# A change to a kernel

A Trainium2 kernel in raw Bass. Each change is traced through the code before it is run; then its result is given, and at the end why.

## The inputs

From the reference program:

~~~python
D_MODEL = 1024
BATCH = 1
SEQ = 512
DEPTH = 1
D_MIX = D_MODEL
HEAD_SIZE = 64
RWKV_DIM = D_MIX // 2
RWKV_HEADS = RWKV_DIM // HEAD_SIZE
POOL_DIM = D_MIX - RWKV_DIM
POOL_WINDOWS = (2, 4, 8, 16)
POOL_GROUPS = len(POOL_WINDOWS)
POOL_GROUP_DIM = POOL_DIM // POOL_GROUPS
DECAY_LORA = max(32, int(round(1.8 * D_MODEL ** 0.5 / 32)) * 32)
AAA_LORA = max(32, int(round(1.8 * D_MODEL ** 0.5 / 32)) * 32)
GATE_LORA = max(32, int(round(0.6 * D_MODEL ** 0.8 / 32)) * 32)
N_DIR = 2
RWKV_IN = 3 * RWKV_DIM + N_DIR * DECAY_LORA + N_DIR * AAA_LORA + GATE_LORA
D_IN = RWKV_IN + POOL_DIM
RWKV_SPLITS = (RWKV_DIM, 2 * RWKV_DIM, 3 * RWKV_DIM,
               3 * RWKV_DIM + N_DIR * DECAY_LORA,
               3 * RWKV_DIM + N_DIR * DECAY_LORA + N_DIR * AAA_LORA)
GN_EPS = 64e-5
RMS_EPS = 1e-5
N_KEYS = 128
N_EXPERTS = N_KEYS * N_KEYS
PEER_HEADS = 8
PEER_TOPK = 16
PEER_QDIM = 256
PEER_KHALF = PEER_QDIM // 2
PEER_BLOCK = 128
DEPTH_2 = 2
CHUNK = 64
def setup_inputs(seed=0):
    out = dict(first_inputs(seed))
    for name, value in second_inputs(seed + 1).items():
        if name != "x":
            out[name + "_2"] = value
    return out
def setup_inputs(seed=0):
    import zlib
    import numpy as np
    out = dict(_drawn_inputs(seed))
    spreads = {}
    factors = {'mem_norm_2': 8.0,
     'gla_gate_b_2': 3.506,
     'gla_out_norm_2': 13.565,
     'mem_qk_norm_2': 8.0,
     'conv_b_2': 2.848}
    for name, (base, spread) in spreads.items():
        noise = np.random.default_rng([zlib.crc32(name.encode()), seed]).standard_normal(out[name].shape)
        drawn = base * np.exp(spread * noise) if base else spread * noise
        out[name] = __import__('jax').numpy.asarray(drawn.astype(out[name].dtype))
    for name, factor in factors.items():
        out[name] = (out[name] * factor).astype(out[name].dtype)
    return out
~~~

## The kernel

This version passes the check below. Parts that the changes do not touch are left out, as marked.

~~~python
from contextlib import ExitStack, contextmanager
import concourse.bass as bass
from concourse import mybir
F32 = mybir.dt.float32
BF16 = mybir.dt.bfloat16
U32 = mybir.dt.uint32
I32 = mybir.dt.int32
ALU = mybir.AluOpType
ACT = mybir.ActivationFunctionType
AX = mybir.AxisListType.X
P = 128
S = 512
ST = S // P
# ... lines 14 to 35 left out
GH = 4
GK = 96
GV = 192
GC = 64
# ... lines 40 to 67 left out
def col(c, name, at=0, n=1, parts=P):
    first = COLUMN_AT[name] + at
    return c.cols[0:parts, first:first + n]
# ... lines 71 to 75 left out
        made = c.semaphore(nc, "const_made")
# ... lines 77 to 116 left out
def norm(nc, c, name, src, dst, gain, eps, tiles=DT, n=S, refined=False, parts=None):
    with ExitStack() as ctx:
        sq = ctx.enter_context(nc.sbuf_tensor(f"{name}_sq", [P, tiles, n], F32))
        rms = ctx.enter_context(nc.sbuf_tensor(f"{name}_rms", [P, n], F32))
        inv = ctx.enter_context(nc.sbuf_tensor(f"{name}_inv", [P, n], F32))
# ... lines 122 to 127 left out
        squared = c.semaphore(nc, f"{name}_squared")
        scaled = c.semaphore(nc, f"{name}_scaled")
        scaled_sq = c.semaphore(nc, f"{name}_pool_squared")
        summed = c.semaphore(nc, f"{name}_summed")
        rooted = c.semaphore(nc, f"{name}_rooted")
# ... lines 133 to 188 left out
    def __init__(self, nc, c, ctx, name, w, per_piece, pieces, turn, width=P, raw=None):
# ... lines 190 to 219 left out
    def products(self, pe, i, b, out, x_high, x_low, rows=lambda k: P, ready=None):
# ... lines 221 to 237 left out
def project_split(nc, c, name, w, dst, tiles, m=P, scale=1.0, slots=2):
# ... lines 239 to 286 left out
        half = DT // 2
# ... lines 288 to 391 left out
    steps = 2 * FT // slots
    at = COLUMN_AT[conv]
# ... lines 394 to 476 left out
def tile3(a, i):
    return a[:, bass.ds(i, 1), :].rearrange("p a t -> p (a t)")
def mixer_in(nc, c, w, p_t, keep):
    slots = 4
    steps = IN_TILES // slots
# ... lines 482 to 546 left out
        sq = ctx.enter_context(nc.sbuf_tensor("gates_sq", [P, 2, S], F32))
# ... lines 548 to 550 left out
        inv = ctx.enter_context(nc.sbuf_tensor("gates_inv", [P, RT, S], F32))
# ... lines 552 to 555 left out
        squared = c.semaphore(nc, "gates_squared")
        summed = c.semaphore(nc, "gates_summed")
        rooted = c.semaphore(nc, "gates_rooted")
# ... lines 559 to 680 left out
        sums = ctx.enter_context(nc.sbuf_tensor("pool_sums", [P, 2, width], F32))
        pooled = ctx.enter_context(nc.sbuf_tensor("pool_pooled", [P, 4, S], F32))
        w = ctx.enter_context(nc.sbuf_tensor("pool_w", [P, 4, P], F32))
        per = ctx.enter_context(nc.sbuf_tensor("pool_inv_count", [P, 4, S], F32))
# ... lines 685 to 689 left out
        ready = c.semaphore(nc, "pool_ready")
# ... lines 691 to 737 left out
        sq = ctx.enter_context(nc.sbuf_tensor("gn_sq", [P, RT, S], F32))
        rms = ctx.enter_context(nc.sbuf_tensor("gn_rms", [P, RT, S], F32))
        log = ctx.enter_context(nc.sbuf_tensor("gn_log", [P, RT, S], F32))
# ... lines 741 to 744 left out
        summed = c.semaphore(nc, "gn_summed")
        centred = c.semaphore(nc, "gn_centred")
        squared = c.semaphore(nc, "gn_squared")
        spread = c.semaphore(nc, "gn_spread")
        rooted = c.semaphore(nc, "gn_rooted")
        chain = c.semaphore(nc, "gn_chain")
        logged = c.semaphore(nc, "gn_logged")
# ... lines 752 to 797 left out
class Steps:
    def __init__(self, sem, names, start=0):
        self.sem, self.names, self.next, self.start = sem, names, 0, start
    def begin(self, engine):
        engine.sem_inc(self.sem, self.start)
    def ends(self, instruction, name):
        assert self.names[self.next % len(self.names)] == name, (self.names[self.next % len(self.names)], name)
        self.next += 1
        return instruction.then_inc(self.sem, 1)
    def wait(self, engine, turn, name):
        engine.wait_ge(self.sem, turn * len(self.names) + self.names.index(name) + 1 + self.start)
    def wait_before(self, engine, turn):
        engine.wait_ge(self.sem, turn * len(self.names) + self.start)
# ... lines 811 to 817 left out
        def sb(name, shape):
            return ctx.enter_context(nc.sbuf_tensor(f"scan_{name}", shape, F32))
        def two(name, shape):
            return [sb(f"{name}{d}", shape) for d in range(2)]
        def sem(name):
            return c.semaphore(nc, f"scan_{name}")
        restart = sb("restart", [P, S])
# ... lines 825 to 838 left out
        state = sb("state", [P, 2, P])
# ... lines 840 to 860 left out
        pe_s = [Steps(sem(f"products_done{d}"), pe_names) for d in range(2)]
        dve_s = [Steps(sem(f"vector_done{d}"), dve_names) for d in range(2)]
        act_s = [Steps(sem(f"scalar_done{d}"), act_names) for d in range(2)]
        pool_s = [Steps(sem(f"pool_done{d}"), pool_names) for d in range(2)]
# ... lines 865 to 867 left out
        nothing = lambda at: None
# ... lines 869 to 1162 left out
    tiles = 2 * HEADS
    with ExitStack() as ctx:
        weights = SplitWeights(nc, c, ctx, "wq_w", wq, DT, 1, slots)
        keys = ctx.enter_context(nc.sbuf_tensor("wq_keys", [P, slots, KEYS], F32))
# ... lines 1167 to 1195 left out
                def score(s):
                    pe.wait_ge(loaded[s], i * 16 + 16)
                    pe.wait_ge(q_ready, i * slots + s + 1)
                    pe.wait_ge(kept, i * slots + s + 1)
                    for t in range(ST):
                        mm = nc.tensor.matmul(pk[s][:, t, :], q[:, s, t * P:(t + 1) * P], keys[:, s, :], start=True, stop=True)
                    mm.then_inc(scored, 1)
# ... lines 1203 to 1226 left out
        half = 2 * HEADS
        def sb(name, shape, dt=F32):
            return ctx.enter_context(nc.sbuf_tensor(f"topk_{name}", shape, dt))
        self.nc, self.scores, self.idx, self.gate = nc, scores, idx, gate
# ... lines 1231 to 1262 left out
        rows = found.shape[1]
# ... lines 1264 to 1292 left out
        both = best[:, :, :].rearrange("p (h a) k -> p h a k", a=2)
# ... lines 1294 to 1321 left out
    def raise_(self, act, t):
        act.wait_ge(self.tops, t + 1)
        self.nc.scalar.activation(self.shifted[:, :, :], self.shifted[:, :, :], ACT.Exp).then_inc(self.exps, 1)
# ... lines 1325 to 1333 left out
        def sb(name, shape):
            return ctx.enter_context(nc.sbuf_tensor(f"mem_{name}", shape, F32))
        mem = sb("x", [P, DT, MEM])
        sq = sb("sq", [P, DT, MEM])
        log = sb("log", [P, MEM])
        inv = sb("inv", [P, MEM])
        eps = sb("eps", [P, 1])
# ... lines 1341 to 1355 left out
        pe_s = Steps(c.semaphore(nc, "mem_products_done"), ["sum", "k0", "v0", "k1", "v1", "len0", "len1"])
        act_s = Steps(c.semaphore(nc, "mem_scalar_done"), ["sq", "log", "inv", "scaled0", "scaled1", "key_sq0", "key0", "v0", "key_sq1", "key1", "v1"]
                      + ["key_log0", "key_inv0", "key_log1", "key_inv1", "gain0", "gain1"])
        pool_s = Steps(c.semaphore(nc, "mem_pool_done"), ["eps", "unit", "key0", "key1"])
# ... lines 1360 to 1457 left out
        def sb(name, shape, dt=F32):
            return ctx.enter_context(nc.sbuf_tensor(f"eu_{name}", shape, dt))
        def sem(name):
            return c.semaphore(nc, f"eu_{name}")
# ... lines 1462 to 1467 left out
        rows = [topk.scores[:, 0, n * 8:(n + 1) * 8, :].rearrange("p a k -> p (a k)") for n in range(2)]
# ... lines 1469 to 1477 left out
        left = sb("left", [P, P])
# ... lines 1479 to 1502 left out
        turned = sem("turned")
# ... lines 1504 to 1727 left out
def experts_second(nc, c, v, act_d, g_d, idx, dots, gate):
    ahead = SLOTS - 1
    oct_ = BODY
    chunks = DENSE // CHUNK
    with ExitStack() as ctx:
        def sb(name, shape, dt=F32):
            return ctx.enter_context(nc.sbuf_tensor(f"ev_{name}", shape, dt))
        def sem(name):
            return c.semaphore(nc, f"ev_{name}")
# ... lines 1737 to 1743 left out
        rows = sb("rows", [P, 4, D])
# ... lines 1745 to 1756 left out
        made = sem("made")
# ... lines 1758 to 1892 left out
def head_norm(nc, c, name, x, gains, n=S):
    tiles = len(gains)
    with ExitStack() as ctx:
        sq = ctx.enter_context(nc.sbuf_tensor(f"{name}_sq", [P, 2, n], F32))
        log = ctx.enter_context(nc.sbuf_tensor(f"{name}_log", [P, 2, n], F32))
        inv = ctx.enter_context(nc.sbuf_tensor(f"{name}_inv", [P, 2, n], F32))
        gain = ctx.enter_context(nc.sbuf_tensor(f"{name}_gain", [P, tiles], F32))
        ps = [ctx.enter_context(nc.psum_tensor(f"{name}_ps{s}", [P, 512], F32)) for s in range(2)]
        squared = c.semaphore(nc, f"{name}_squared")
        summed = c.semaphore(nc, f"{name}_summed")
        logged = c.semaphore(nc, f"{name}_logged")
        inverted = c.semaphore(nc, f"{name}_inverted")
        gain_made = c.semaphore(nc, f"{name}_gain_made")
        scaled = c.semaphore(nc, f"{name}_scaled")
        with nc.Block() as block:
            @block.scalar
            def _(act):
                nc.scalar.preload_act_table_set("natural_log_exp_and_others")
                for j in range(tiles + 1):
# ... lines 1912 to 1915 left out
                    if j:
# ... lines 1917 to 1919 left out
                        nc.scalar.activation(log[:, i % 2, :], ps[i % 2][:, 0:n], ACT.Ln, scale=1.0 / HEAD,
                                             bias=c.eps[:, 0:1]).then_inc(logged, 1)
# ... lines 1922 to 1942 left out
def bias_strips(nc, c, one_hot, table, scratch, strips, lam):
    far = 5 * P
    with ExitStack() as ctx:
        hot = ctx.enter_context(nc.sbuf_tensor("bias_hot", [BUCKETS, far], F32))
        tab = ctx.enter_context(nc.sbuf_tensor("bias_table", [BUCKETS, DH], F32))
        line = ctx.enter_context(nc.sbuf_tensor("bias_line", [DH, far], F32))
        turned = ctx.enter_context(nc.sbuf_tensor("bias_turned", [P, DH, S], F32))
# ... lines 1950 to 1952 left out
        kept = c.semaphore(nc, "bias_kept")
# ... lines 1954 to 1962 left out
        summed = c.semaphore(nc, "bias_summed")
# ... lines 1964 to 2014 left out
def diff_attention(nc, c, qk, v, strips, lam):
    with ExitStack() as ctx:
        def sb(name, shape):
            return ctx.enter_context(nc.sbuf_tensor(f"da_{name}", shape, F32))
        def sem(name):
            return c.semaphore(nc, f"da_{name}")
        steps = 2 * ST
        q = sb("q", [P, 2, S])
        k = sb("k", [P, 2, S])
        vh = sb("v", [P, 2, ST, P])
        logits = sb("logits", [P, 2, 2, S])
        low = sb("low", [P, 2, 2])
        sums = sb("sums", [P, 2, 2])
        per = sb("per", [P, 2, 2])
        weights_t = sb("weights_t", [P, 2, ST, P])
        out = sb("out", [P, S])
        sq = sb("sq", [P, S])
        inv = sb("inv", [P, S])
        gain = sb("gain", [P, 1])
        ps = [[ctx.enter_context(nc.psum_tensor(f"da_ps{a}{b}", [P, S], F32)) for b in range(2)] for a in range(2)]
        pt = [ctx.enter_context(nc.psum_tensor(f"da_pt{a}", [P, ST, P], F32)) for a in range(2)]
        po = ctx.enter_context(nc.psum_tensor("da_po", [P, S], F32))
        pn = ctx.enter_context(nc.psum_tensor("da_pn", [P, S], F32))
        made = sem("gain_made")
# ... lines 2039 to 2058 left out
        pe_s = Steps(sem("products_done"), pe_names, start=1)
        dve_s = Steps(sem("vector_done"), dve_names)
        act_s = Steps(sem("scalar_done"), act_names)
        pool_s = Steps(sem("pool_done"), ["q0", "k0", "v0", "q1", "k1", "v1"])
        with nc.Block() as block:
# ... lines 2064 to 2073 left out
            def _(pe):
# ... lines 2075 to 2080 left out
                with pe.Fori(0, DH // 2) as h:
                    for s in range(steps + 2):
# ... lines 2083 to 2093 left out
                        if s >= 2:
                            i = s - 2
                            e, at = i // ST, i % ST
                            if at == 0:
                                pool_s.wait(pe, h, f"v{e}")
                            if i == ST:
                                dve_s.wait(pe, h, "out0")
# ... lines 2101 to 2117 left out
            def _(dve):
# ... lines 2119 to 2121 left out
                def finish(e):
                    act_s.wait(dve, h, f"inv{e}")
                    dve_s.wait(dve, h, f"out{e}")
                    dve_s.ends(nc.vector.scalar_tensor_tensor(out=tile3(c.y, h * 2 + e), in0=out[:, :], scalar=gain[:, 0:1], in1=inv[:, :],
                                                              op0=ALU.mult, op1=ALU.mult), f"y{e}")
                nc.vector.memset(c.eps[:, 0:1], EPS).then_inc(made, 1)
                nc.vector.tensor_scalar(gain[:, :], col(c, "diff_out"), 1.0 - LAM_INIT, None, ALU.mult).then_inc(made, 1)
                dve.wait_ge(made, 2)
                with dve.Fori(0, DH // 2) as h:
                    for s in range(steps + 1):
# ... lines 2132 to 2135 left out
                        def biased(j):
                            pe_s.wait(dve, h, f"qk{s}{j}")
                            if s >= 2:
                                pe_s.wait(dve, h, f"t{s - 2}")
                            bias = strips[:, bass.ds(h * 2 + s // ST, 1), S - n_new:S].rearrange("p a m -> p (a m)")
# ... lines 2141 to 2156 left out
                        if s:
                            dve_s.wait(dve, h, f"scale{i}")
# ... lines 2159 to 2172 left out
            def _(act):
# ... lines 2174 to 2176 left out
                def root(e):
                    pe_s.wait(act, h, f"norm{e}")
                    act_s.ends(nc.scalar.activation(sq[:, :], pn[:, :], ACT.Ln, scale=1.0 / P, bias=c.eps[:, 0:1]), f"log{e}")
                    act_s.wait(act, h, f"log{e}")
                    act_s.ends(nc.scalar.activation(inv[:, :], sq[:, :], ACT.Exp, scale=-0.5), f"inv{e}")
                nc.scalar.preload_act_table_set("natural_log_exp_and_others")
                act.wait_ge(made, 2)
                with act.Fori(0, DH // 2) as h:
                    for s in range(steps + 1):
                        if s < steps:
                            n = (s % ST + 1) * P
                            for j in range(2):
                                dve_s.wait(act, h, f"max{s}{j}")
                                mine = logits[:, s % 2, j, 0:n]
# ... lines 2191 to 2205 left out
def memory_attention(nc, c, name, q, k, v, tile_at):
    with ExitStack() as ctx:
        def sb(name_, shape):
            return ctx.enter_context(nc.sbuf_tensor(f"{name}_{name_}", shape, F32))
        def sem(name_):
            return c.semaphore(nc, f"{name}_{name_}")
# ... lines 2212 to 2214 left out
        sums = sb("sums", [P, 2, 2])
        w_t = sb("w_t", [P, 2, 4, P])
        ps = [ctx.enter_context(nc.psum_tensor(f"{name}_ps{a}", [P, 2, S], F32)) for a in range(2)]
        pt = [ctx.enter_context(nc.psum_tensor(f"{name}_pt{a}", [P, 4, P], F32)) for a in range(2)]
        po = [ctx.enter_context(nc.psum_tensor(f"{name}_po{a}", [P, S], F32)) for a in range(2)]
        spread = sem("v_spread")
# ... lines 2221 to 2226 left out
        turned = sem("turned")
        kept = sem("kept")
        summed = sem("summed")
        steps = [(t, s) for t in range(2) for s in range(ST)]
        n_steps = len(steps)
        with nc.Block() as block:
            @block.gpsimd
            def _(pool):
                nc.gpsimd.memset(vz[:, :, :, :], 0.0).then_inc(spread, 1)
                pool.wait_ge(spread, 1)
# ... lines 2237 to 2240 left out
            def _(pe):
                for i in range(n_steps + 2):
# ... lines 2243 to 2250 left out
                    if i >= 2:
# ... lines 2252 to 2255 left out
                        for n in range(4):
                            h, kt = n // 2, n % 2
                            mm = nc.tensor.matmul(po[t][:, s * P:(s + 1) * P], vz[:, kt, 2 * t + h, :], w_t[:, j % 2, n, :],
                                                  start=(n == 0), stop=(n == 3))
                        mm.then_inc(summed, 1)
                    if 1 <= i <= n_steps:
# ... lines 2262 to 2265 left out
                        for n in range(4):
                            h, kt = n // 2, n % 2
                            mm = nc.tensor.transpose(pt[j % 2][:, n, :], w[:, j % 2, h, kt * P:(kt + 1) * P], c.ident[:, :])
                        mm.then_inc(turned, 1)
            @block.vector
            def _(dve):
                for i in range(n_steps + 1):
# ... lines 2273 to 2275 left out
                    if i:
# ... lines 2277 to 2280 left out
                        mine = w[:, j % 2, :, :]
                        nc.vector.tensor_tensor(mine, mine, sums[:, j % 2, :].unsqueeze(2).to_broadcast([P, 2, MEM]),
                                                ALU.mult).then_inc(weighed, 1)
            @block.scalar
            def _(act):
                nc.scalar.preload_act_table_set("natural_log_exp_and_others")
                for i in range(n_steps + 1):
                    if i < n_steps:
                        act.wait_ge(maxed, i + 1)
                        if i >= 2:
                            act.wait_ge(turned, i - 1)
                        for h in range(2):
                            nc.scalar.activation(w[:, i % 2, h, :], ps[i % 2][:, h, 0:MEM], ACT.Exp, bias=low[:, i % 2, h:h + 1],
                                                 accum_out=sums[:, i % 2, h:h + 1]).then_inc(raised, 1)
                    if i:
                        j = i - 1
                        act.wait_ge(turned, j + 1)
                        if j >= 2:
                            act.wait_ge(summed, j - 1)
                        nc.scalar.activation(w_t[:, j % 2, :, :], pt[j % 2][:, :, :], ACT.Copy).then_inc(kept, 1)
                for t in range(2):
                    act.wait_ge(summed, (t + 1) * ST)
                    nc.scalar.activation(c.y[:, tile_at + t, :], po[t][:, :], ACT.Copy)
def gla_gates(nc, c, gl, gate_w, log_a, r):
    with ExitStack() as ctx:
        gw = ctx.enter_context(nc.sbuf_tensor("gg_w", [16, GH * GK], F32))
        x = ctx.enter_context(nc.sbuf_tensor("gg_x", [GK, GH, S], F32))
        size = ctx.enter_context(nc.sbuf_tensor("gg_size", [GK, GH, S], F32))
        ps = ctx.enter_context(nc.psum_tensor("gg_ps", [P, GH, S], F32))
# ... lines 2310 to 2313 left out
        with nc.Block() as block:
# ... lines 2315 to 2319 left out
            def _(pe):
                pe.wait_ge(loaded, 16)
                for h in range(GH):
# ... lines 2323 to 2325 left out
            def _(act):
                for h in range(GH):
                    act.wait_ge(product, h + 1)
                    nc.scalar.activation(x[:, h, :], ps[0:GK, h, :], ACT.Identity, bias=col(c, "gate_b", h, parts=GK)).then_inc(raised, 1)
                act.wait_ge(raised, GH)
                nc.scalar.activation(size[:, :, :], x[:, :, :], ACT.Abs).then_inc(raised, 1)
                act.wait_ge(raised, GH + 1)
                nc.scalar.activation(size[:, :, :], size[:, :, :], ACT.Exp, scale=-1.0).then_inc(raised, 1)
                act.wait_ge(raised, GH + 2)
                nc.scalar.activation(size[:, :, :], size[:, :, :], ACT.Ln, bias=c.ones[0:GK, 0:1]).then_inc(raised, 1)
                nc.scalar.activation(r[0:GK, :, :], r[0:GK, :, :], ACT.Silu)
            @block.vector
            def _(dve):
                dve.wait_ge(raised, GH + 1)
                nc.vector.tensor_scalar(x[:, :, :], x[:, :, :], 0.0, None, ALU.min).then_inc(lowered, 1)
                dve.wait_ge(lowered, 1)
                dve.wait_ge(raised, GH + 3)
                nc.vector.tensor_tensor(x[:, :, :], x[:, :, :], size[:, :, :], ALU.subtract).then_inc(lowered, 1)
                dve.wait_ge(lowered, 2)
# ... lines 2345 to 2350 stand in the diff
        def sem(name):
            return c.semaphore(nc, f"gla_{name}")
        restart = sb("restart", [GK, S])
        g = sb("g", [GK, S])
# ... lines 2355 to 2404 stand in the diff
                def then(ins):
                    nonlocal count
# ... lines 2407 to 2508 stand in the diff
            return ctx.enter_context(nc.sbuf_tensor(name, shape, dt))
        c = Chip()
        c.x = sb("residual", [P, DT, S])
        c.y = sb("mixed", [P, 10, S])
        c.cols = sb("columns_sb", [P, N_COLUMNS])
        c.ident = sb("ident", [P, P])
        c.ones = sb("ones", [P, P])
        c.ones64 = sb("ones64", [P, P])
        c.upper = sb("upper", [P, P])
        c.upper_eq = sb("upper_eq", [P, P])
        c.lower = sb("lower", [P, P])
        c.lower_eq = sb("lower_eq", [P, P])
        c.eps = sb("eps", [P, 1])
        c.h = sb("normed", [P, DT, S])
        constants(nc, c, a["x"], a["columns"])
        mixer(nc, c, a)
        clear_semaphores(nc, c)
        c.mem_k = [sb(f"mem_k{n}", [P, 2, MEM]) for n in range(2)]
        c.mem_v = [sb(f"mem_v{n}", [P, MT, MEM_HEADS * HEAD]) for n in range(2)]
        mixed_onto_residual(nc, c, "out0", a["w_out"], DT)
        experts(nc, c, a)
        clear_semaphores(nc, c)
        norm(nc, c, "norm_f", c.x, c.x, "norm_f", RMS_EPS)
        for layer in range(2):
# ... lines 2533 to 2535 left out
            if layer == 0:
                mixed_onto_residual(nc, c, "out1", a["w_out_diff"], DT)
            else:
                mixed_onto_residual(nc, c, "out2", a["w_out_gla"], 10, rows=lambda k: GK if k < 8 else P)
            with nc.sbuf_tensor(f"ff_high{layer}", [P, FT, S], F32) as ff_high, nc.sbuf_tensor(f"ff_low{layer}", [P, FT, S], F32) as ff_low:
# ... lines 2541 to 2550 left out
def normed_parts(nc, c, name, eps=EPS, refined=False):
    with nc.sbuf_tensor(f"{name}_high", [P, DT, S], F32) as c.h_high, nc.sbuf_tensor(f"{name}_low", [P, DT, S], F32) as c.h_low:
        norm(nc, c, name, c.x, c.h, name, eps, refined=refined, parts=(c.h_high, c.h_low))
        yield
def mixed_onto_residual(nc, c, name, w, k_tiles, rows=lambda k: P):
    with nc.sbuf_tensor(f"{name}_y_high", [P, k_tiles, S], F32) as high, nc.sbuf_tensor(f"{name}_y_low", [P, k_tiles, S], F32) as low:
        residual_split(nc, c, name, w, k_tiles, high, low, whole=c.y, rows=rows)
def mixer(nc, c, a):
    with ExitStack() as ctx:
        def sb(name, shape):
            return ctx.enter_context(nc.sbuf_tensor(f"mix_{name}", shape, F32))
        p_t = sb("p", [P, IN_TILES, S])
        with nc.sbuf_tensor("in_keep", [P, IN_TILES], F32) as keep:
# ... lines 2564 to 2568 left out
        with ExitStack() as inner:
            kk, lw, decay_a, kd = (inner.enter_context(nc.sbuf_tensor(f"mix_{n}", [P, t, S], F32))
# ... lines 2571 to 2575 left out
def add_directions(nc, c, p_t):
    with nc.Block() as block:
        @block.vector
        def _(dve):
            for m in range(RT):
                forward = p_t[:, T_POOL + m, :]
                nc.vector.tensor_tensor(forward, forward, c.y[:, m, :], ALU.add)
def experts(nc, c, a):
    act_d = nc.dram_tensor("expert_act", [KEYS, P, DENSE], F32).ap()
    g_d = nc.dram_tensor("expert_gates", [DENSE // CHUNK, P, KEYS, CHUNK], F32).ap()
    with ExitStack() as ctx:
        def sb(name, shape, dt=F32):
            return ctx.enter_context(nc.sbuf_tensor(f"expert_{name}", shape, dt))
# ... lines 2589 to 2592 left out
        with nc.sbuf_tensor("scores", [P, ST, 2 * HEADS, KEYS], F32) as scores, normed_parts(nc, c, "norm2", RMS_EPS, refined=True):
            peer_scores(nc, c, a["wq"], a["keys_t"], scores)
            with ExitStack() as inner:
                topk = TopK(nc, c, inner, scores, idx, gate)
# ... lines 2597 to 2599 left out
def attention_layer(nc, c, a, layer):
    with ExitStack() as ctx:
        def sb(name, shape):
            return ctx.enter_context(nc.sbuf_tensor(f"at{layer}_{name}", shape, F32))
        scale = float(HEAD) ** -0.5
        v = sb("v", [P, ST, 768])
        project_tokens_split(nc, c, f"v{layer}", a[f"w_v{layer}"], v, 2, 384)
        if layer == 0:
            qk = sb("qk", [P, 14, S])
# ... lines 2609 to 2616 left out
        else:
            qk = sb("qk", [P, 2 * GH, S])
# ... lines 2619 to 2625 left out
            log_a = sb("log_a", [P, GH, S])
# ... lines 2627 to 2637 left out
def layout(np, i):
# ... lines 2639 to 2649 left out
    two = lambda v: np.concatenate([v, v])
    columns = {
        "norm1": i["norm1_w"], "mu0": mu[0], "mu1": mu[1], "w0": i["w0"], "a0": i["a0"], "k_k": i["k_k"],
        "k_a": i["k_a"], "r_k": i["r_k"], "ln_w": i["ln_x_w"], "ln_b": i["ln_x_b"],
        "pool_scale": i["pool_scale"], "norm2": i["norm2_w"], "norm_f": i["norm_f_w"],
        "diff_q": two(i["diff_qk_norm_2"][0, 0]), "diff_k": two(i["diff_qk_norm_2"][0, 1]),
        "diff_out": i["diff_out_norm_2"],
# ... lines 2657 to 2664 left out
    columns = {k: as_columns(v) for k, v in columns.items()}
# ... lines 2666 to 2699 left out
    for n in range(2):
        kv = i["w_mem_kv_2"][n]
# ... lines 2702 to 2707 left out
def shape_constants(np):
    t = np.arange(S)
    inv = [1.0 / (np.clip(t + w // 2, 0, S) - np.clip(t - w // 2, 0, S)) for w in POOL_WINDOWS]
    rel = np.arange(5 * P) - (S - 1)
    half = BUCKETS // 2
# ... lines 2713 to 2730 left out
~~~

## The check

Each version is built for the chip and then run in the instruction-level simulator with its race detector on. The run must end, and the outputs must be finite and agree with the reference within bounds. A version can fail by a data race, a semaphore race, a deadlock, NaN or inf, wrong values, a read of memory that it has not written, or a refusal by the build. The simulator fills memory that was never written with NaN and refuses most reads of bytes that still belong to an earlier tile.

## Change 1, to the kernel above

~~~diff
--- before.py
+++ after.py
@@ -2345,6 +2345,7 @@
                 nc.vector.tensor_scalar(log_a[0:GK, :, :], x[:, :, :], 1.0 / TAU, None, ALU.mult)
 def gla_attention(nc, c, qk, v, r, log_a):
     chunks = S // GC
+    steps = chunks - 1
     with ExitStack() as ctx:
         def sb(name, shape, dt=F32):
             return ctx.enter_context(nc.sbuf_tensor(f"gla_{name}", shape, dt))
@@ -2355,50 +2356,51 @@
         eg = sb("eg", [GK, S])
         ieg = sb("ieg", [GK, S])
         left = sb("left", [GK, S])
-        q_past = sb("q_past", [GK, S])
+        q_past = sb("q_past", [GK, 3, S])
         q_future = sb("q_future", [GK, S])
         k_past = sb("k_past", [GK, S])
         k_future = sb("k_future", [GK, S])
-        decay = sb("decay", [GK, chunks])
+        decay = sb("decay", [GK, 2, chunks])
         k_left = sb("k_left", [P, ST, GK])
-        vh = sb("v", [P, ST, GV])
-        scores = sb("scores", [P, ST, P])
-        states = sb("states", [GK, chunks, GV])
+        scores = sb("scores", [P, 2, ST, P])
+        states = sb("states", [GK, 2, chunks, GV])
         past = sb("past", [P, P])
         future = sb("future", [P, P])
         mask_past = sb("mask_past", [P, P], I32)
         mask_future = sb("mask_future", [P, P], I32)
         sq = sb("sq", [GK, 2, S])
         inv = sb("inv", [GK, S])
-        y = sb("y", [GK, 2, S])
         ps_past = ctx.enter_context(nc.psum_tensor("gla_ps_past", [P, ST, P], F32))
         ps_future = ctx.enter_context(nc.psum_tensor("gla_ps_future", [P, ST, P], F32))
-        pkv = [ctx.enter_context(nc.psum_tensor(f"gla_pkv{n}", [P, 2, 256], F32)) for n in range(chunks // 2)]
+        pkv = [ctx.enter_context(nc.psum_tensor(f"gla_pkv{n}", [P, 2, 256], F32)) for n in range(3)]
         po = [ctx.enter_context(nc.psum_tensor(f"gla_po{n}", [P, S], F32)) for n in range(2)]
-        kv_at = lambda n: pkv[n // 4 * 2 + n % 2][0:GK, n // 2 % 2, 0:GV]
-        pt, pn = pkv[chunks // 2 - 1][:, :, :].rearrange("p a b -> p (a b)"), ps_past[:, :, :].rearrange("p a b -> p (a b)")
-        made = sem("masks_made")
-        ready = sem("masks_ready")
+        shared = ctx.enter_context(nc.psum_tensor("gla_shared", [P, S], F32))
+        pt, pn = shared[:, :], shared[0:GK, :]
+        kv_at = lambda n: pkv[n // 2 % 3][0:GK, n % 2, 0:GV]
+        made, ready = sem("masks_made"), sem("masks_ready")
+        summed, gaps = sem("decays_summed"), sem("decays_left")
+        eg_made, ieg_made, left_made, decay_made = sem("eg"), sem("ieg"), sem("left_raised"), sem("decay")
+        qp_made, qf_made, kp_made, kf_made, kl_made = sem("q_past"), sem("q_future"), sem("k_past"), sem("k_future"), sem("k_left")
+        past_done, future_done, turned = sem("past_done"), sem("future_done"), sem("k_left_turned")
+        past_kept, future_kept, kl_kept = sem("past_kept"), sem("future_kept"), sem("k_left_kept")
+        kv_done, state_made, out_done = sem("kv_done"), sem("state_made"), sem("out_done")
+        squared, normed, logged, rooted = sem("squared"), sem("normed"), sem("logged"), sem("rooted")
+        y_made, z_made = sem("y_made"), sem("z_made")
         pool_met, dve_met = sem("pool_wait_met"), sem("vector_wait_met")
-        pe_s = Steps(sem("products_done"), ["past", "future", "turned"] + [f"kv{n}" for n in range(chunks)] + ["out0", "out1", "norm"], start=1)
-        dve_s = Steps(sem("vector_done"), ["g", "left", "k_left", "k_past", "k_future", "scored_past", "scored_future", "k_kept"]
-                      + [f"state{n}" for n in range(1, chunks)] + ["y0", "y1", "z0", "z1"])
-        act_s = Steps(sem("scalar_done"), ["eg", "ieg", "left", "decay", "sq0", "sq1", "log", "inv"])
-        pool_s = Steps(sem("pool_done"), ["v", "q_past", "q_future"])
         with nc.Block() as block:
             @block.gpsimd
             def _(pool):
-                with pool.Fori(0, GH) as h:
-                    pe_s.wait_before(pool, h)
+                for h in range(GH):
+                    pool.wait_ge(eg_made, h + 1)
+                    if h >= 3:
+                        pool.wait_ge(out_done, 2 * (h - 2))
                     pool.sem_inc(pool_met, 1)
-                    pool_s.ends(nc.gpsimd.tensor_copy(vh[:, :, :], v[:, :, bass.ds(h * GV, GV)]), "v")
-                    q = tile3(qk, h)[0:GK, :]
-                    act_s.wait(pool, h, "eg")
+                    nc.gpsimd.tensor_tensor(q_past[:, h % 3, :], qk[0:GK, h, :], eg[:, :], ALU.mult).then_inc(qp_made, 1)
+                    pool.wait_ge(ieg_made, h + 1)
+                    if h:
+                        pool.wait_ge(future_done, h)
                     pool.sem_inc(pool_met, 1)
-                    pool_s.ends(nc.gpsimd.tensor_tensor(q_past[:, :], q, eg[:, :], ALU.mult), "q_past")
-                    act_s.wait(pool, h, "ieg")
-                    pool.sem_inc(pool_met, 1)
-                    pool_s.ends(nc.gpsimd.tensor_tensor(q_future[:, :], q, ieg[:, :], ALU.mult), "q_future")
+                    nc.gpsimd.tensor_tensor(q_future[:, :], qk[0:GK, h, :], ieg[:, :], ALU.mult).then_inc(qf_made, 1)
             @block.vector
             def _(dve):
                 count = 0
@@ -2407,102 +2409,200 @@
                     count += 1
                     ins.then_inc(made, 1)
                     dve.wait_ge(made, count)
+                by_chunk = lambda x: x[:, :].rearrange("p (n s) -> p n s", s=GC)
+                def decays(h):
+                    if h:
+                        dve.wait_ge(decay_made, h)
+                    nc.vector.tensor_tensor_scan(g[:, :], restart[:, :], log_a[0:GK, h, :], 0.0, ALU.mult, ALU.add).then_inc(summed, 1)
+                    dve.wait_ge(summed, h + 1)
+                    if h:
+                        dve.wait_ge(turned, h)
+                    nc.vector.tensor_tensor(by_chunk(left), by_chunk(g)[:, :, GC - 1:GC].to_broadcast([GK, chunks, GC]), by_chunk(g),
+                                            ALU.subtract).then_inc(gaps, 1)
+                def key_past(h):
+                    dve.wait_ge(ieg_made, h + 1)
+                    if h:
+                        dve.wait_ge(past_done, h)
+                    nc.vector.tensor_tensor(k_past[:, :], qk[0:GK, GH + h, :], ieg[:, :], ALU.mult).then_inc(kp_made, 1)
+                def key_future(h):
+                    dve.wait_ge(eg_made, h + 1)
+                    if h:
+                        dve.wait_ge(future_done, h)
+                    nc.vector.tensor_tensor(k_future[:, :], qk[0:GK, GH + h, :], eg[:, :], ALU.mult).then_inc(kf_made, 1)
+                def key_left(h):
+                    dve.wait_ge(left_made, h + 1)
+                    nc.vector.tensor_tensor(left[:, :], qk[0:GK, GH + h, :], left[:, :], ALU.mult).then_inc(kl_made, 1)
+                def keep_scores(h):
+                    mine = scores[:, h % 2, :, :]
+                    spread = lambda mask: mask[:, :].unsqueeze(1).to_broadcast([P, ST, P])
+                    dve.wait_ge(past_done, h + 1)
+                    if h >= 2:
+                        dve.wait_ge(out_done, 2 * (h - 1))
+                    dve.sem_inc(dve_met, 1)
+                    nc.vector.copy_predicated(mine, spread(mask_past), ps_past[:, :, :]).then_inc(past_kept, 1)
+                    dve.wait_ge(future_done, h + 1)
+                    dve.wait_ge(past_kept, h + 1)
+                    dve.sem_inc(dve_met, 1)
+                    nc.vector.copy_predicated(mine, spread(mask_future), ps_future[:, :, :]).then_inc(future_kept, 1)
+                    dve.wait_ge(turned, h + 1)
+                    if h:
+                        dve.wait_ge(kv_done, steps * h)
+                    nc.vector.tensor_copy(k_left[:, :, :], pt.rearrange("p (a b) -> p a b", a=ST)[:, :, 0:GK]).then_inc(kl_kept, 1)
+                def state(h, n):
+                    if n == 1:
+                        dve.wait_ge(decay_made, h + 1)
+                    else:
+                        dve.wait_ge(state_made, steps * h + n - 1)
+                    dve.wait_ge(kv_done, steps * h + min((n + 1) // 2 * 2, steps))
+                    nc.vector.scalar_tensor_tensor(out=states[:, h % 2, n, :], in0=states[:, h % 2, n - 1, :], scalar=decay[:, h % 2, n - 1:n],
+                                                   in1=kv_at(n - 1), op0=ALU.mult, op1=ALU.add).then_inc(state_made, 1)
+                def finish(h):
+                    dve.wait_ge(rooted, h + 1)
+                    for a in range(2):
+                        nc.vector.scalar_tensor_tensor(out=c.y[0:GK, h * 2 + a, :], in0=po[a][0:GK, :], scalar=col(c, "gla_out", a, parts=GK),
+                                                       in1=inv[:, :], op0=ALU.mult, op1=ALU.mult).then_inc(y_made, 1)
+                    for a in range(2):
+                        dve.wait_ge(y_made, 2 * h + a + 1)
+                        nc.vector.tensor_tensor(c.y[0:GK, h * 2 + a, :], c.y[0:GK, h * 2 + a, :], r[0:GK, h * 2 + a, :], ALU.mult).then_inc(z_made, 1)
+                then(nc.vector.memset(restart[:, :], 1.0))
+                then(nc.vector.memset(restart[:, ::GC], 0.0))
+                decays(0)
                 then(nc.vector.tensor_copy(past[:, :], c.upper_eq[:, :]))
                 then(nc.vector.tensor_copy(future[:, :], c.lower[:, :]))
                 then(nc.vector.memset(past[0:GC, GC:P], 0.0))
                 then(nc.vector.memset(future[GC:P, 0:GC], 0.0))
+                key_past(0)
+                key_future(0)
+                key_left(0)
                 then(nc.vector.tensor_copy(mask_past[:, :], past[:, :]))
                 then(nc.vector.tensor_copy(mask_future[:, :], future[:, :]))
-                then(nc.vector.memset(scores[:, :, :], 0.0))
-                then(nc.vector.memset(states[:, :, :], 0.0))
-                then(nc.vector.memset(restart[:, :], 1.0))
-                then(nc.vector.memset(restart[:, ::GC], 0.0))
+                then(nc.vector.memset(scores[:, :, :, :], 0.0))
+                then(nc.vector.memset(states[:, :, 0, :], 0.0))
                 nc.vector.memset(c.eps[:, 0:1], EPS).then_inc(ready, 1)
-                by_chunk = lambda x: x[:, :].rearrange("p (n s) -> p n s", s=GC)
-                with dve.Fori(0, GH) as h:
-                    pe_s.wait_before(dve, h)
-                    k = tile3(qk, h + GH)[0:GK, :]
-                    dve_s.ends(nc.vector.tensor_tensor_scan(g[:, :], restart[:, :], tile3(log_a, h)[0:GK, :], 0.0, ALU.mult, ALU.add), "g")
-                    dve_s.wait(dve, h, "g")
-                    dve_s.ends(nc.vector.tensor_tensor(by_chunk(left), by_chunk(g)[:, :, GC - 1:GC].to_broadcast([GK, chunks, GC]), by_chunk(g),
-                                                       ALU.subtract), "left")
-                    act_s.wait(dve, h, "left")
-                    dve_s.ends(nc.vector.tensor_tensor(left[:, :], k, left[:, :], ALU.mult), "k_left")
-                    dve_s.ends(nc.vector.tensor_tensor(k_past[:, :], k, ieg[:, :], ALU.mult), "k_past")
-                    dve_s.ends(nc.vector.tensor_tensor(k_future[:, :], k, eg[:, :], ALU.mult), "k_future")
-                    for x, bank, mask in (("past", ps_past, mask_past), ("future", ps_future, mask_future)):
-                        pe_s.wait(dve, h, x)
-                        dve.sem_inc(dve_met, 1)
-                        dve_s.ends(nc.vector.copy_predicated(scores[:, :, :], mask[:, :].unsqueeze(1).to_broadcast([P, ST, P]), bank[:, :, :]), f"scored_{x}")
-                        if x == "past":
-                            dve_s.wait(dve, h, "scored_past")
-                    pe_s.wait(dve, h, "turned")
-                    dve_s.ends(nc.vector.tensor_copy(k_left[:, :, :], pt[:, 0:ST * P].rearrange("p (a b) -> p a b", a=ST)[:, :, 0:GK]), "k_kept")
-                    act_s.wait(dve, h, "decay")
-                    pe_s.wait(dve, h, f"kv{chunks - 1}")
-                    for n in range(1, chunks):
-                        dve_s.ends(nc.vector.scalar_tensor_tensor(out=states[:, n, :], in0=states[:, n - 1, :], scalar=decay[:, n - 1:n],
-                                                                  in1=kv_at(n - 1), op0=ALU.mult, op1=ALU.add), f"state{n}")
-                        dve_s.wait(dve, h, f"state{n}")
-                    act_s.wait(dve, h, "inv")
-                    for a in range(2):
-                        dve_s.ends(nc.vector.scalar_tensor_tensor(out=y[:, a, :], in0=po[a][0:GK, :], scalar=col(c, "gla_out", a, parts=GK),
-                                                                  in1=inv[:, :], op0=ALU.mult, op1=ALU.mult), f"y{a}")
-                    dve_s.wait(dve, h, "y1")
-                    for a in range(2):
-                        dve_s.ends(nc.vector.tensor_tensor(tile3(c.y, h * 2 + a)[0:GK, :], y[:, a, :], tile3(r, h * 2 + a)[0:GK, :],
-                                                           ALU.mult), f"z{a}")
-                    dve_s.wait(dve, h, "z1")
+                for s in range(GH + 1):
+                    if s < GH:
+                        keep_scores(s)
+                    if s + 1 < GH:
+                        decays(s + 1)
+                    if s < GH:
+                        for n in range(1, chunks):
+                            state(s, n)
+                            if s + 1 < GH:
+                                if n == 3:
+                                    key_past(s + 1)
+                                if n == 4:
+                                    key_future(s + 1)
+                                if n == 5:
+                                    key_left(s + 1)
+                    if s:
+                        finish(s - 1)
             @block.scalar
             def _(act):
+                def raise_(h):
+                    act.wait_ge(summed, h + 1)
+                    if h:
+                        act.wait_ge(qp_made, h)
+                        act.wait_ge(kf_made, h)
+                    nc.scalar.activation(eg[:, :], g[:, :], ACT.Exp).then_inc(eg_made, 1)
+                    if h:
+                        act.wait_ge(qf_made, h)
+                        act.wait_ge(kp_made, h)
+                    nc.scalar.activation(ieg[:, :], g[:, :], ACT.Exp, scale=-1.0).then_inc(ieg_made, 1)
+                    act.wait_ge(gaps, h + 1)
+                    nc.scalar.activation(left[:, :], left[:, :], ACT.Exp).then_inc(left_made, 1)
+                    if h >= 2:
+                        act.wait_ge(state_made, steps * (h - 1))
+                    nc.scalar.activation(decay[:, h % 2, :], g[:, GC - 1::GC], ACT.Exp).then_inc(decay_made, 1)
+                def root(h):
+                    for a in range(2):
+                        act.wait_ge(out_done, 2 * h + a + 1)
+                        if h:
+                            act.wait_ge(normed, h)
+                        nc.scalar.activation(sq[:, a, :], po[a][0:GK, :], ACT.Square).then_inc(squared, 1)
+                    act.wait_ge(normed, h + 1)
+                    if h:
+                        act.wait_ge(y_made, 2 * h)
+                    else:
+                        act.wait_ge(ready, 1)
+                    nc.scalar.activation(inv[:, :], pn, ACT.Ln, scale=1.0 / GV, bias=c.eps[0:GK, 0:1]).then_inc(logged, 1)
+                    act.wait_ge(logged, h + 1)
+                    nc.scalar.activation(inv[:, :], inv[:, :], ACT.Exp, scale=-0.5).then_inc(rooted, 1)
                 nc.scalar.preload_act_table_set("natural_log_exp_and_others")
-                act.wait_ge(ready, 1)
-                with act.Fori(0, GH) as h:
-                    dve_s.wait(act, h, "g")
-                    act_s.ends(nc.scalar.activation(eg[:, :], g[:, :], ACT.Exp), "eg")
-                    act_s.ends(nc.scalar.activation(ieg[:, :], g[:, :], ACT.Exp, scale=-1.0), "ieg")
-                    dve_s.wait(act, h, "left")
-                    act_s.ends(nc.scalar.activation(left[:, :], left[:, :], ACT.Exp), "left")
-                    act_s.ends(nc.scalar.activation(decay[:, :], g[:, GC - 1::GC], ACT.Exp), "decay")
-                    for a in range(2):
-                        pe_s.wait(act, h, f"out{a}")
-                        act_s.ends(nc.scalar.activation(sq[:, a, :], po[a][0:GK, :], ACT.Square), f"sq{a}")
-                    pe_s.wait(act, h, "norm")
-                    act_s.ends(nc.scalar.activation(inv[:, :], pn[0:GK, :], ACT.Ln, scale=1.0 / GV, bias=c.eps[0:GK, 0:1]), "log")
-                    act_s.wait(act, h, "log")
-                    act_s.ends(nc.scalar.activation(inv[:, :], inv[:, :], ACT.Exp, scale=-0.5), "inv")
+                raise_(0)
+                for s in range(GH + 1):
+                    if s + 1 < GH:
+                        raise_(s + 1)
+                    if s:
+                        root(s - 1)
             @block.tensor
             def _(pe):
-                pe_s.begin(pe)
-                with pe.Fori(0, GH) as h:
-                    for x, of, keys, queries in (("past", "k_past", k_past, q_past), ("future", "k_future", k_future, q_future)):
-                        dve_s.wait(pe, h, of)
-                        pool_s.wait(pe, h, f"q_{x}")
-                        bank = ps_past if x == "past" else ps_future
-                        for t in range(ST):
-                            here = slice(t * P, (t + 1) * P)
-                            mm = nc.tensor.matmul(bank[:, t, :], keys[:, here], queries[:, here], start=True, stop=True)
-                        pe_s.ends(mm, x)
+                def score(h):
+                    pe.wait_ge(kp_made, h + 1)
+                    pe.wait_ge(qp_made, h + 1)
+                    if h:
+                        pe.wait_ge(past_kept, h)
+                    for t in range(ST):
+                        here = slice(t * P, (t + 1) * P)
+                        mm = nc.tensor.matmul(ps_past[:, t, :], k_past[:, here], q_past[:, h % 3, here], start=True, stop=True)
+                    mm.then_inc(past_done, 1)
+                    pe.wait_ge(kf_made, h + 1)
+                    pe.wait_ge(qf_made, h + 1)
+                    if h:
+                        pe.wait_ge(future_kept, h)
+                    for t in range(ST):
+                        here = slice(t * P, (t + 1) * P)
+                        mm = nc.tensor.matmul(ps_future[:, t, :], k_future[:, here], q_future[:, here], start=True, stop=True)
+                    mm.then_inc(future_done, 1)
+                    pe.wait_ge(kl_made, h + 1)
+                    if h >= 2:
+                        pe.wait_ge(logged, h - 1)
                     for t in range(ST):
                         mm = nc.tensor.transpose(pt[:, t * P:t * P + GK], left[:, t * P:(t + 1) * P], c.ident[0:GK, 0:GK])
-                    pe_s.ends(mm, "turned")
-                    dve_s.wait(pe, h, "k_kept")
-                    for n in range(chunks):
-                        t, rows = n // 2, slice(n % 2 * GC, (n % 2 + 1) * GC)
-                        pe_s.ends(nc.tensor.matmul(kv_at(n), k_left[rows, t, :], vh[rows, t, :], start=True, stop=True), f"kv{n}")
-                    dve_s.wait(pe, h, f"state{chunks - 1}")
+                    mm.then_inc(turned, 1)
+                def kv(h, n):
+                    if n == 0:
+                        pe.wait_ge(kl_kept, h + 1)
+                        if h:
+                            pe.wait_ge(state_made, steps * h)
+                    if n == 6:
+                        pe.wait_ge(state_made, steps * h + 2)
+                    t, rows = n // 2, slice(n % 2 * GC, (n % 2 + 1) * GC)
+                    nc.tensor.matmul(kv_at(n), k_left[rows, t, :], v[rows, t, h * GV:(h + 1) * GV], start=True, stop=True).then_inc(kv_done, 1)
+                def output(h, a):
+                    if a == 0:
+                        pe.wait_ge(state_made, steps * (h + 1))
+                        pe.wait_ge(future_kept, h + 1)
+                    if h:
+                        pe.wait_ge(y_made, 2 * (h - 1) + a + 1)
+                    at = h * GV + a * GK
+                    for t in range(ST):
+                        nc.tensor.matmul(po[a][0:GK, t * P:(t + 1) * P], v[:, t, at:at + GK], scores[:, h % 2, t, :], start=True, stop=False)
+                        for n in (2 * t, 2 * t + 1):
+                            here = slice(n * GC, (n + 1) * GC)
+                            mm = nc.tensor.matmul(po[a][0:GK, here], states[:, h % 2, n, a * GK:(a + 1) * GK], q_past[:, h % 3, here],
+                                                  start=False, stop=(n % 2 == 1))
+                    mm.then_inc(out_done, 1)
+                def lengths(h):
+                    pe.wait_ge(squared, 2 * h + 2)
+                    if h + 1 < GH:
+                        pe.wait_ge(kl_kept, h + 2)
+                    if h:
+                        pe.wait_ge(logged, h)
                     for a in range(2):
-                        half = slice(a * GK, (a + 1) * GK)
-                        for t in range(ST):
-                            nc.tensor.matmul(po[a][0:GK, t * P:(t + 1) * P], vh[:, t, half], scores[:, t, :], start=True, stop=False)
-                            for n in (2 * t, 2 * t + 1):
-                                here = slice(n * GC, (n + 1) * GC)
-                                mm = nc.tensor.matmul(po[a][0:GK, here], states[:, n, half], q_past[:, here], start=False, stop=(n % 2 == 1))
-                        pe_s.ends(mm, f"out{a}")
-                    act_s.wait(pe, h, "sq1")
-                    for a in range(2):
-                        mm = nc.tensor.matmul(pn[0:GK, :], c.ones[0:GK, 0:GK], sq[:, a, :], start=(a == 0), stop=(a == 1))
-                    pe_s.ends(mm, "norm")
+                        mm = nc.tensor.matmul(pn, c.ones[0:GK, 0:GK], sq[:, a, :], start=(a == 0), stop=(a == 1))
+                    mm.then_inc(normed, 1)
+                for s in range(GH + 1):
+                    if s < GH:
+                        score(s)
+                        for n in range(6):
+                            kv(s, n)
+                    if s:
+                        output(s - 1, 0)
+                    if s < GH:
+                        kv(s, 6)
+                    if s:
+                        output(s - 1, 1)
+                        lengths(s - 1)
 def build(nc, a, out):
     with ExitStack() as ctx:
         def sb(name, shape, dt=F32):
~~~

### Trace

1. Hunks in order.
- Hunk 1 adds `steps = chunks - 1` = 7.
- Hunk 2, buffers: `q_past` gets 3 slots; `decay`, `scores`, `states` get 2; `vh` and `y` go. `pkv` shrinks to 3 tensors, `shared` is new and holds `pt` and `pn`, and `kv_at` is remapped. The `Steps` objects become single semaphores. The Pool loop is unrolled.
- Hunk 3: the DVE, ACT and PE programs are unrolled and pipelined over `s` = 0..4. The `states` memset covers chunk 0 only. `finish` writes `c.y` in place. PE reads `v` directly and runs 7 kv products, not 8.

2. PSUM space. `ps_past` 1 bank, `ps_future` 1, `pkv` 3 × (2·256·4 = 2048 B) = 3, `po` 2, `shared` 1: 8 banks, the same total as before. SBUF per partition grows by 4096 (`q_past`) + 2048 (`scores`) + 6144 (`states`) + 32 and loses 3072 + 4096, about 5 KiB net; the total cannot be formed from the printed lines.

3. The mapping `kv_at`. Old: `pkv[n // 4 * 2 + n % 2][0:GK, n // 2 % 2, ...]` gives banks 0,1,0,1,2,3,2,3 for n = 0..7, so even and odd n never share a bank. New: `pkv[n // 2 % 3][0:GK, n % 2, 0:GV]` gives:
- n=0: bank 0, half 0; n=1: bank 0, half 1
- n=2, 3: bank 1; n=4, 5: bank 2; n=6: bank 0, half 0.

4. Which PE rows does each kv product use? `rows = slice(n % 2 * GC, (n % 2 + 1) * GC)`: partitions 0–63 for even n, 64–127 for odd n, in both `k_left[rows, t, :]` and `v[rows, t, ...]`. K is 64. The Trainium skill, "TensorE: Matmul & The Clock Gate", states that the row tile follows the start partition of the operands in SBUF, and that matmuls in distinct row groups run concurrently. So `kv(h,0)` is row tile 0 and `kv(h,1)` is row tile 64. Both write output partitions 0–95, quadrants 0–2.

5. Is anything between `kv(0,0)` and `kv(0,1)`? The loop is `for n in range(6): kv(s, n)`. Waits in `kv` exist only under `if n == 0` and `if n == 6`. No wait on `kv_done` stands on PE. So `kv(0,0)` and `kv(0,1)` are issued back to back, from different row tiles, into `pkv[0]`, same quadrants, columns 0–191 and 256–447. The Trainium skill, "PSUM — Partial Sum Buffer", states that different row tiles may not access one bank at the same time, that software has to synchronise them, and that such a pair raises the collision error; disjoint columns of the bank do not avoid a collision. In-order completion of matmuls does not keep the writes from overlapping. The old mapping kept the parities in separate banks. This is a bank conflict on the first head, repeated for pairs (2,3), (4,5) and every head.

6. DVE read of `pkv` against PE writes. `state(h,n)` waits `kv_done >= 7h + min((n+1)//2*2, 7)`: n=1→2, 2→2, 3→4, 4→4, 5→6, 6→6, 7→7. Each bank is complete before its read. `kv(h,6)` waits `state_made >= 7h+2`, after both reads of bank 0; `kv(h,0)` waits `7h`. Closed.

7. The bank `shared`. PE order: transposes of score(0), transposes of score(1), lengths(0), score(2), lengths(1), score(3), lengths(2), lengths(3).
- Transposes(1) against the DVE copy of `pt` for head 0: PE passed `kl_kept >= 1` in `kv(0,0)`.
- lengths(h) waits `kl_kept >= h+2`; for h=3, `kv(3,0)` already waited for 4.
- Transposes(2) wait `logged >= 1`, the Ln read of lengths(0); lengths(h) waits `logged >= h`.
No overlap remains here.

8. The banks `po`. output(h,a) waits `y_made >= 2(h-1)+a+1`. ACT reads `po[a]` in root(h) before `rooted`, which `finish` awaits, and the next write follows `y_made`. ACT's square of head h+1 waits `out_done`, which follows `y_made`, so ACT and DVE do not meet in a bank. The accumulation flags are unchanged: each t finishes before the next `start=True`.

9. Single buffers.
- `g`: decays(h) waits `decay_made >= h`, the last ACT reader; the DVE subtract of h−1 is covered through `gaps`, which ACT awaited before that.
- `left`: waits `turned >= h`, then `gaps`, `left_made`, `kl_made`.
- `eg`, `ieg`: waits on `qp_made`, `kf_made`, `qf_made`, `kp_made` at h.
- `k_past`, `k_future`, `q_future`: `past_done`, `future_done` at h.
- `k_left`: `kv_done >= 7h`.
- `inv`: `y_made >= 2h`. `sq`: `normed >= h`.
All readers are covered.

10. Slotted buffers. `q_past` slot 0 at h=3 waits `out_done >= 2`. `scores` slot 0 at h=2 waits `out_done >= 2`. `states` slot 0 at h=2: DVE passed that same wait in keep_scores(2). `decay` at h=2 waits `state_made >= 7`. state(1,1) reads `states[:,1,0,:]`, set by the memset under `then`; chunks 1..7 are written before output waits `state_made >= 7(h+1)`. The future product of `scores` and the masks are ordered by `then` and `future_kept`. `eps` is awaited by `ready` in root(0).

11. Deadlock? s=0: decays(0), raise_(0), keys(0), Pool(0), score(0), keep_scores(0), kv 0–5, decays(1), states 1–2, kv 6. key_past(1) needs raise_(1), which needs `summed >= 2` and head-0 counts: met. s=1: keep_scores(1) needs score(1) and `kv_done >= 7`; output(0,0) needs `state_made >= 7`; kv(1,6) needs 9. ACT runs raise_(2) before root(0); it needs decays(2), which needs `turned >= 2`: met. lengths(0) needs `squared >= 2`, `kl_kept >= 2`. finish(0) follows. s=2: transposes(2) need `logged >= 1`, from root(0); output(1,0) needs finish(0), which precedes keep_scores(2). s=3: raise_(3) came before root(1) and needs `state_made >= 14`, given at s=1; Pool h=3 needs `out_done >= 2`. s=4: output(3) needs finish(2) at DVE s=3, which needs lengths(2) at PE s=3. No cycle.

12. Semaphores. Each has one incrementing engine with in-order completion. About 27 new ones replace 4; the count since `clear_semaphores` is in lines left out.

13. Values. kv(7) was never read, so dropping it is neutral. `v[:, t, at:at + GK]` equals the old `vh[:, t, half]`. `finish` orders the in-place product by `y_made`.

14. Weighing. The cross-engine waits close and no cycle appears. The one fault found is step 5: two adjacent matmuls from row tiles 0 and 64 write one PSUM bank with no wait, on every schedule, first at `kv(0,0)`/`kv(0,1)`. The forecast is a failure by PSUM bank conflict.

Verdict before the run: it fails with a data race (chance of passing: 14 in 100).

### Result

The version failed with a data race.

~~~text
PsumBankConflict: PSUM bank conflict (core 0): PE WRITE(gla_pkv0) and the earlier PE WRITE(gla_pkv0) both use PSUM bank 2, partitions 0-31, and nothing orders them: the earlier instruction is PE instruction #14799 and engine PE is only synchronized with PE instructions through #14798. PSUM collision: two Tensor Engine matmuls from different row tiles (stationary operands at SBUF partitions 0 and 64, tiling mode 64x128) write the same PSUM bank quadrant (partitions 0-95 and 0-95) without ordering. The PE array runs different row tiles of one tiling mode concurrently; on trn2 this is NRT error 1004 (PSUM_COLLISION) at 4 or more fp32 columns per matmul and silently wrong sums at 1-2 columns.
Prior Instruction I-19681 :  PE Matmult wait:S[gla_k_left_kept]>=1 out=[dt.float32@gla_pkv0_set:[[512, 96], [1, 192]]] in=[dt.float32@at1_v_set:[[3072, 64], [1, 192]], dt.float32@gla_k_left_set:[[384, 64], [1, 96]]] start_tensor_calc=True stop_tensor_calc=True tile_size=(64, 128) tile_position=(0, 0)  update:S[gla_kv_done]++1
Current Instruction I-19682 :  PE Matmult out=[dt.float32@gla_pkv0_set+256:[[512, 96], [1, 192]]] in=[dt.float32@at1_v_set+196608:[[3072, 64], [1, 192]], dt.float32@gla_k_left_set+24576:[[384, 64], [1, 96]]] start_tensor_calc=True stop_tensor_calc=True tile_size=(64, 128) tile_position=(64, 0)  update:S[gla_kv_done]++1
~~~

## Trying a fix

Step 5 found this: the message's I-19681 and I-19682 are `kv(0,0)` and `kv(0,1)`, row tiles 0 and 64, both into `gla_pkv0`. Repair: each odd product waits for its even partner's `kv_done`; seven products split by parity would need four banks without reuse, and `pkv` has three.

~~~diff
--- before.py
+++ after.py
@@ -2565,4 +2565,6 @@
                         if h:
                             pe.wait_ge(state_made, steps * h)
+                    if n % 2:
+                        pe.wait_ge(kv_done, steps * h + n)
                     if n == 6:
                         pe.wait_ge(state_made, steps * h + 2)
~~~

Before `kv(h, n)` with odd n, PE has issued exactly `7h + n` increments of `kv_done`, so the wait can be met and covers the even partner in that bank. This closes pairs (0,1), (2,3) and (4,5). `kv(h, 6)` and the next head already wait on `state_made`, after the bank's last reads. No buffer or semaphore is added. The remaining risk is a fault that the stop at head 0 hid; the recounted waits show none. Chance of passing: 88 in 100.

The patched version passed the check.

The pass confirms that a `kv_done` wait before each odd product orders the pair in its bank, and the check found no later fault behind it; the patched version was not run on a chip. The patch cures the fault: the second product now starts only after the first has completed. It gives up the overlap of the two row tiles within a pair. `kv_at` is the other place to mend, by keeping the two parities in separate banks; with the three banks of `pkv` that needs a bank to be reused under further waits.

## Why change 1 failed

Software must order writes from different row tiles of one tiling mode to one bank × quadrant; the Trainium skill, "PSUM — Partial Sum Buffer", says so. Before the change, `pkv[n // 4 * 2 + n % 2]` protected these products, since it gave each parity its own banks.

At 192 fp32 columns a chip would raise error 1004, per that page; not run on a chip.

The trace in hindsight. Step 5 decided it, on the bank map of step 3 and the row tiles of step 4.

Step 12 says "About 27 new ones": the count is 26.

Steps 2 and 12 rested on left-out lines; the build and the run of the patched version settle that SBUF space and semaphores sufficed. The trace named no second fault, and the patched version showed none.

To carry over. When the PSUM destinations of matmuls that use only some of the array's row groups are repacked, list for each bank and 32-partition quadrant the start partitions of the operands of the matmuls that write it. Matmuls from different row tiles of one tiling mode that write one bank × quadrant need a completion wait or an explicit drain between them, or another bank or quadrant for one of them, or one row tile for both, even at disjoint columns.
